# A change to a kernel

A Trainium2 kernel in Tile. Each change is traced through the code before it is run; then its result is given, and at the end why.

## The inputs

From the reference program:

~~~python
D_MODEL = 1024
BATCH = 1
SEQ = 512
DEPTH = 1
D_MIX = D_MODEL
DIFF_WIDTH = D_MIX // 2
DIFF_HEADS = 4
DIFF_QK_DIM = 64
DIFF_V_DIM = DIFF_WIDTH // DIFF_HEADS
NSA_WIDTH = D_MIX - DIFF_WIDTH
NSA_HEADS = 8
NSA_HEAD_DIM = NSA_WIDTH // NSA_HEADS
NSA_KV_HEADS = 2
NSA_GROUP = NSA_HEADS // NSA_KV_HEADS
CMP_BLOCK = 32
CMP_STRIDE = 16
CMP_HIDDEN = 256
SEL_BLOCK = 64
SEL_TOPK = 8
N_LOCAL_BLOCKS = 2
FORCE_BONUS = 1000.0
WINDOW = 512
Q_BLOCK = 128
SEL_Q_BLOCK = 32
RMS_EPS = 1e-6
NEG_BIG = -1e30
COL_DIFF_Q = DIFF_HEADS * 2 * DIFF_QK_DIM
COL_DIFF_K = DIFF_HEADS * 2 * DIFF_QK_DIM
COL_DIFF_V = DIFF_WIDTH
COL_DIFF_Z = DIFF_WIDTH
COL_NSA_Q = NSA_WIDTH
COL_NSA_KV = 6 * NSA_KV_HEADS * NSA_HEAD_DIM
COL_NSA_Z = NSA_WIDTH
COL_NSA_GATE = 3 * NSA_HEADS
IN_COLS = COL_DIFF_Q + COL_DIFF_K + COL_DIFF_V + COL_DIFF_Z + COL_NSA_Q + COL_NSA_KV + COL_NSA_Z + COL_NSA_GATE
D_CONV = 512
CONV_K = 3
N_HEADS = 8
HEAD_DIM = 64
D_ATTN = N_HEADS * HEAD_DIM
N_IDX_HEADS = 8
def setup_inputs(seed=0):
    out = dict(first_inputs(seed))
    for name, value in second_inputs(seed + 1).items():
        if name != "x":
            out[name + "_2"] = value
    return out
def setup_inputs(seed=0):
    import zlib
    import numpy as np
    out = dict(_drawn_inputs(seed))
    spreads = {}
    factors = {'norm_g': 2.673,
     'diff_q_norm_g': 4.71,
     'diff_k_norm_g': 5.756,
     'diff_lambda_q1': 34.09,
     'diff_lambda_k2': 3.112,
     'diff_subln_g': 4.824,
     'nsa_q_norm_g': 8.0,
     'nsa_k_norm_g': 8.0,
     'cmp_pos': 3.667,
     'cmp_b1': 8.0,
     'g_mix_2': 2.696,
     'b_gate_2': 8.0,
     'g_ffn_2': 11.792,
     'g_final_2': 7.745,
     'rel_bias_2': 3.434}
    for name, (base, spread) in spreads.items():
        noise = np.random.default_rng([zlib.crc32(name.encode()), seed]).standard_normal(out[name].shape)
        drawn = base * np.exp(spread * noise) if base else spread * noise
        out[name] = __import__('jax').numpy.asarray(drawn.astype(out[name].dtype))
    for name, factor in factors.items():
        out[name] = (out[name] * factor).astype(out[name].dtype)
    return out
~~~

## The kernel

This version passes the check below. Parts that the changes do not touch are left out, as marked.

~~~python
import contextlib
import heapq
import math
import concourse.bass as bass
import concourse.tile as tile
from concourse import mybir
from concourse.masks import make_identity
F32 = mybir.dt.float32
F32R = mybir.dt.float32r
AF = mybir.ActivationFunctionType
OP = mybir.AluOpType
AX = mybir.AxisListType.X
P = 128
T = 512
NT = 4
D = 1024
EPS = 1e-6
NEG = -1e30
TAKEN = -3e38
D_FF = 2816
# ... lines 21 to 27 stand in the diff
CMPAT = 1
ORDER = "dk0 dQ0 kvc dv0 nQ0:01 nkv0:01 dz nkv1 nz nQ1 dQ1 dk1 dv1"
POOL = {"s": 3, "d": 0, "n": 1, "i": 2, "t": 3, "b": 1, "f": 1}
WARM = 24
XP = 2
SPLITS = 3000
BOTH = 0
TAIL = {"d": 1, "n": 0, "b": 2, "c": 0}
BUFS = {"k8": 13, "k4": 13, "k2": 19, "kh": 4, "sm": 28}
def span(i):
    return (i + 1) * P
class Kernel:
    def __init__(self, tc, pool, psum, dram, h):
        self.tc = tc
        self.nc = tc.nc
        self.pool = pool
        self.psum = psum
        self.dram = dram
        self.h = h
        self.clock = 0.0
        self.pending = []
        self.tails = []
        self.serial = 0
        self.queue = []
        self.after = None
        self.busy = False
        self.done = set()
        self.units = []
        self.raws = {}
        self.parts = {}
        self.loaded = 0
        self.split = 0
        self.taken = 0
        self.phase = "s"
        self.credit = 0.0
        self.filling = False
    def t(self, cls, shape, dt=F32, name="w"):
        return self.pool.tile(shape, dt, name=name, tag=cls, bufs=BUFS[cls])
    def const(self, shape, name, dt=F32):
        return self.pool.tile(shape, dt, name=name, tag="c_" + name, bufs=1)
    def ps(self, shape, dt=F32, name="ps"):
        return self.psum.tile(shape, dt, name=name, tag="ps", bufs=8)
    def spend(self, ns):
        self.clock += ns
# ... lines 72 to 74 left out
        while self.pending and self.pending[0][0] <= self.clock:
# ... lines 76 to 80 left out
    def defer(self, ns, fn, tag=None):
        heapq.heappush(self.pending, (self.clock + ns, self.serial, tag, fn))
        self.serial += 1
    def flush(self, tag=None):
        was, self.busy = self.busy, True
        while True:
            due = [e for e in self.pending if tag is None or e[2] == tag]
            if not due:
                break
            e = min(due, key=lambda e: e[:2])
            self.pending.remove(e)
            heapq.heapify(self.pending)
            e[3]()
        self.busy = was
    def drain(self, tag=None):
        while any(tag is None or e[2] == tag for e in self.pending):
            if not self.step():
                self.advance()
    def dense(self, tag, gen):
        self.queue.append((tag, gen, self.after))
    def step(self):
        while self.queue:
            tag, gen, after = self.queue[0]
            if after is not None and after not in self.done:
                return False
            try:
                next(gen)
                return True
            except StopIteration:
                self.queue.pop(0)
                self.done.add(tag)
        return False
    def later(self, fn, keep):
        self.tails.append(fn)
        while len(self.tails) > keep:
            self.tails.pop(0)()
        return fn
    def settle(self, fn=None):
        while self.tails if fn is None else fn in self.tails:
            self.tails.pop(0)()
    def fill(self, ns):
        self.credit = min(self.credit + ns, ns + 1300)
        while self.credit > 0 and self.queue:
            self.filling = True
            went = self.step()
            self.filling = False
            if not went:
                break
    def ensure(self, *tags):
        for tag in tags:
            while tag not in self.done:
                assert self.step() or tag in self.done, tag
            self.drain(tag) if DRAIN else self.flush(tag)
# ... lines 134 to 140 left out
    def mm3(self, out, a, b, start, stop):
        (ah, al), (bh, bl) = a, b
        self.mm(out, ah, bh, start, False)
        self.mm(out, ah, bl, False, False)
        self.mm(out, al, bh, False, stop)
    def tr(self, out, in_, ident):
        self.nc.tensor.transpose(out, in_, ident)
        self.cost = getattr(self, "cost", 0.0) + (56.0 if in_.dtype == F32R else 109.0)
    def tick(self):
        c, self.cost = getattr(self, "cost", 0.0), 0.0
        if self.filling and not self.busy:
            self.credit -= c
        self.spend(c)
    def unit(self, srcs, nk, n, cls="k4", ns=5160.0):
        self.units.append((srcs, nk, n, cls, ns))
    def _load(self):
        srcs, nk, n, cls, _ = self.units[self.loaded]
        raw = self.t(cls, [P, nk, n], F32, "raw")
        for c0, ap in srcs:
            self.nc.sync.dma_start(raw[:, :, c0:c0 + ap.shape[-1]], ap)
        self.raws[self.loaded] = raw
        self.loaded += 1
    def _split(self):
        _, nk, n, cls, _ = self.units[self.split]
        raw = self.raws.pop(self.split)
        hi = self.t(cls, [P, nk, n], F32R, "whi")
        lo = self.t(cls, [P, nk, n], F32R, "wlo")
        self.nc.scalar.copy(hi, raw)
        every = POOL[self.phase]
        (self.nc.gpsimd if every and self.split % every == 0 else self.nc.vector).tensor_tensor(
            lo, raw, hi.bitcast(F32), op=OP.subtract)
        self.parts[self.split] = (hi, lo)
        self.split += 1
    def prefetch(self, ahead):
        while self.loaded < min(max(self.taken, self.split) + ahead, len(self.units)):
            self._load()
    def take(self):
        j = self.taken
        self.taken += 1
        self.prefetch(RAWS)
        while self.split < len(self.units) and (
                self.split <= j or sum(u[4] for u in self.units[j + 1:self.split]) < SPLITS):
            if self.split >= self.loaded:
                if self.split > j:
                    break
                self._load()
            self._split()
            self.prefetch(RAWS)
        return self.parts.pop(j)
def krows(w, k0, nk, c0, n):
    return w[k0 * P:(k0 + nk) * P, c0:c0 + n].rearrange("(k p) n -> p k n", p=P)
def parts_of(total, step):
    out, k = [], 0
    while k < total:
        out.append((k, min(step, total - k)))
        k += step
    return out
# ... lines 198 to 203 left out
def build(tc, pool, psum, dram, h):
    nc = tc.nc
    K = Kernel(tc, pool, psum, dram, h)
    t, ps, defer, tick = K.t, K.ps, K.defer, K.tick
    V, A, G = nc.vector, nc.scalar, nc.gpsimd
    x = h["x"][0]
    w_in, w_out = h["w_in"][0], h["w_out"][0]
    w_in2, w_out2 = h["w_in_2"][0], h["w_out_2"][0]
    wa, wb = h["w_branch_a_2"][0], h["w_branch_b_2"][0]
    wg, wu, wd = h["w_ffn_gate_2"][0], h["w_ffn_up_2"][0], h["w_ffn_down_2"][0]
    cw1 = h["cmp_w1"][0]
    out = h["out"][0]
    class Lazy(dict):
        def __missing__(self, name):
            self[name] = MAKE[name]()
            return self[name]
    S, MAKE = Lazy(), {}
    def copy(eng, o, i):
        if eng is A:
            A.copy(o, i)
        else:
            eng.tensor_copy(o, i)
    def sm(n=8, name="s"):
        return t("sm", [P, n], F32, name)
    def f32(ap):
# ... lines 229 to 241 stand in the diff
        def gen():
            banks = None
            for pi, (k0, nk) in enumerate(parts):
                wh, wl = K.take()
                if banks is None:
                    banks = [ps([P, per, n], name="acc") for _ in range(NT // per)]
                last = pi == len(parts) - 1
                for tt in range(NT):
                    a, bank = tt % per, banks[tt // per]
                    for k in range(nk):
                        K.mm3(bank[:, a, :], lhs(k0 + k, tt), (wh[:, k, :], wl[:, k, :]),
                              pi == 0 and k == 0 and a == 0, last and k == nk - 1)
                    if last and a == per - 1:
                        evac(tt - a, per, bank)
                    tick()
                    yield
                for piece in beside:
                    piece.step()
                    yield
        K.dense(tag, gen())
    def gen_i(tag, rhs, w, tiles, evac, nk=8, base=0):
        per = 8 // nk
        groups = [tiles[a:a + per] for a in range(0, len(tiles), per)]
        for grp in groups:
            c0 = base + grp[0] * P
            K.unit([(0, krows(w, 0, nk, c0, P * len(grp)))], nk, P * len(grp))
        def gen():
            for grp in groups:
                wh, wl = K.take()
                for gi, m in enumerate(grp):
                    o = ps([P, T], name="acc")
                    for k in range(nk):
                        a = (wh[:, k, gi * P:(gi + 1) * P], wl[:, k, gi * P:(gi + 1) * P])
                        K.mm3(o, a, rhs(k), k == 0, k == nk - 1)
                        if k % 2 and k < nk - 1:
                            tick()
                            yield
                    evac(m, o)
                    tick()
                    yield
        K.dense(tag, gen())
    def gen_tt(tag, lhs, w, nk, evac, per=1, cls="k4"):
        blocks = parts_of(nk, per)
        for k0, n in blocks:
            K.unit([(0, krows(w[0], w[1] + k0, n, 0, D))], n, D, cls)
        def gen():
            held = [K.take() for _ in blocks]
            for tt in range(NT):
                banks = [ps([P, T], name="acc") for _ in range(2)]
                for c in range(2):
                    s = slice(c * T, (c + 1) * T)
                    for (k0, n), (wh, wl) in zip(blocks, held):
                        for k in range(n):
                            K.mm3(banks[c], lhs(k0 + k, tt), (wh[:, k, s], wl[:, k, s]),
                                  k0 + k == 0, k0 + k == nk - 1)
                    tick()
                    yield
                evac(tt, banks)
                tick()
                yield
        K.dense(tag, gen())
    def rms_rows(halves, gB, both=False):
        ss, r = sm(2), sm(1)
        xn = [t("k2", [P, T], F32, "xn") for _ in range(2)]
        for c, a in enumerate(halves):
            junk = t("k2", [P, T], F32, "junk")
            A.activation(junk, a, AF.Square, scale=1.0 / 32.0, accum_out=ss[:, c:c + 1])
        if both:
            (G if both == 2 else V).tensor_tensor(xn[1], halves[1], gB[:, T:], op=OP.mult)
        G.tensor_scalar(r, ss[:, 0:1], ss[:, 1:2], EPS, op0=OP.add, op1=OP.add)
        G.tensor_tensor(r, r, mhalf, op=OP.pow)
        V.scalar_tensor_tensor(xn[0], halves[0], r, gB[:, :T], op0=OP.mult, op1=OP.mult)
        if both:
            A.activation(xn[1], xn[1], AF.Copy, scale=r)
        else:
            V.scalar_tensor_tensor(xn[1], halves[1], r, gB[:, T:], op0=OP.mult, op1=OP.mult)
        return xn
    def new_hT():
        return [[t("k8", [P, 4, T], F32R, "hT") for _ in range(2)] for _ in range(2)]
    def put_hT(xn, tt, hT):
        for b in range(2):
            pt = ps([P, 4, P], name="pt")
            for k in range(4):
                K.tr(pt[:, k, :], xn[b][:, k * P:(k + 1) * P], identF)
            s = slice(tt * P, (tt + 1) * P)
            A.copy(hT[0][b][:, :, s], pt)
            V.tensor_sub(hT[1][b][:, :, s], pt, f32(hT[0][b][:, :, s]))
        tick()
    def lhs_of(name):
        def f(k, tt):
            a = S[name]
            if K.pending:
                K.flush((name, tt))
            s = slice(tt * P, (tt + 1) * P)
            return a[0][k // 4][:, k % 4, s], a[1][k // 4][:, k % 4, s]
        return f
    def rhs_of(name):
        def f(k):
            a = S[name]
            for tt in range(NT if K.pending else 0):
                K.flush((name, tt))
            return a[0][k // 4][:, k % 4, :], a[1][k // 4][:, k % 4, :]
        return f
    xin = [t("k4", [P, D], F32, "xt") for _ in range(NT)]
    gB1 = t("k4", [P, D], F32, "gB")
    def x_load(tt):
        for c in range(XP):
            a = slice(c * D // XP, (c + 1) * D // XP)
# ... lines 350 to 355 left out
    identF = K.const([P, P], "identF")
    make_identity(nc, identF)
    warm = ps([P, P], name="warm")
    for _ in range(WARM):
# ... lines 360 to 393 left out
        for c, nm in enumerate(("q1", "k1", "q2", "k2")):
# ... lines 395 to 404 left out
        V.tensor_scalar(maskc, dist, 0.0, NEG, op0=OP.is_gt, op1=OP.mult)
# ... lines 406 to 408 left out
        V.tensor_scalar(cmask, cmask, 0.0, NEG, op0=OP.is_gt, op1=OP.mult)
        V.tensor_scalar(rowok, rowok, 31.0, None, op0=OP.is_ge)
        pv = ps([P, NV], name="pt")
# ... lines 412 to 439 left out
        A.activation(sq, view, AF.Square, scale=0.125)
# ... lines 441 to 446 left out
    def cls(n):
# ... lines 448 to 460 left out
    def heads_T(src, n, t0, put, wait, tag):
        def go():
            for a in range(n):
                for eng, dst, srcs in put(a):
                    pt = ps([P, len(srcs), P], F32R, name="pt")
# ... lines 466 to 469 left out
        defer(wait, go, tag)
    def q_evac(dst, qrow, extra=None):
        def evac(t0, n, bank):
# ... lines 473 to 486 left out
    def dk_evac(u):
        def evac(t0, n, bank):
            view = bank.rearrange("p a (c d) -> p (a c) d", d=64)
            r = head_rms(view, 8)
            R = t("k2", [P, 8, 64], F32, "R")
# ... lines 492 to 502 left out
    def dv_evac(u):
        def evac(t0, n, bank):
# ... lines 505 to 511 left out
        V.tensor_scalar(ex, ex, 1.0, None, op0=OP.add)
        V.reciprocal(gates[:, tt, :], ex)
    def softmax_rows(sc, bias, scale, n, z):
        p = t("k2", [P, T], F32, "p")
        nm = sm(1)
        V.tensor_tensor_reduce(out=p[:, :n], in0=sc[:, :n], in1=bias, scale=-scale, scalar=3e38,
                               op0=OP.add, op1=OP.min, accum_out=nm)
# ... lines 519 to 523 left out
    def probs_T(p, i, PT):
        pt = ps([P, i + 1, P], name="pt")
# ... lines 526 to 531 left out
        for src, (dh, dl) in pieces:
# ... lines 533 to 570 left out
    def diff_head(hd, fill):
        u, c0 = hd // 2, 2 * (hd % 2)
# ... lines 573 to 585 left out
                pr = ps([P, 4], name="pt")
# ... lines 587 to 595 left out
                    rb = ps([P, 4, P], name="pt")
# ... lines 597 to 640 left out
        for nm in ("dQ%d", "dKd%d", "dKl%d", "nQ%d", "nK%d"):
            MAKE[nm % u] = lambda: t("k8", [P, 4, T], F32R, "qk")
        MAKE["dV%d" % u] = lambda: t("k8", [P, 2, 4, 256], F32R, "dV")
    for nm in ("dz", "nz"):
        MAKE[nm] = lambda: t("k8", [P, 4, T], F32, "z")
    def z_evac(name, m0):
        def evac(m, o):
# ... lines 648 to 651 left out
    def nkv_evac(g):
        MAKE["nV%d" % g] = nv_make
        def evac(t0, n, bank):
            kv = bank.rearrange("p a (b v d) -> p (a b) v d", v=2, d=64)
            r = head_rms(kv[:, :, 0, :], 4)
            R = t("k2", [P, 2, 2, 64], F32, "R")
# ... lines 658 to 697 left out
    class Compress:
        def __init__(self, v):
            self.v, self.loaded, self.k0 = v, 0, 0
        def load(self):
            if self.loaded < 16:
                K.unit([(0, krows(cw1[self.v], self.loaded, 4, 0, 256))], 4, 256, ns=860.0)
                self.loaded += 4
        def step(self):
            k0, v = self.k0, self.v
            if k0 >= 16:
                return
            if k0 == 0:
                K.flush("cmp")
                self.bank = ps([P, 256], name="acc")
            wh, wl = K.take()
            At = S["At%d" % v]
            for k in range(4):
                a = At[:, k0 + k].rearrange("p l c -> p (l c)")
                K.mm(self.bank, a, wh[:, k, :], k0 + k == 0, False)
                K.mm(self.bank, a, wl[:, k, :], False, k0 + k == 15)
            self.k0 += 4
            if self.k0 == 16:
                H = t("k2", [P, 256], F32, "H")
                A.copy(H, self.bank)
                def go():
                    pt = ps([P, 2, P], name="pt")
                    hid = t("kh", [P, 2, 64], F32, "hid")
                    tmp = t("kh", [P, 2, 64], F32, "tmp")
                    for k in range(2):
                        K.tr(pt[:, k, :], H[:, k * P:(k + 1) * P], identF)
                    for k in range(2):
                        A.activation(tmp[:, k, :], pt[:, k, 0:64], AF.Identity,
                                     bias=vec[:, 29 + 2 * v + k:30 + 2 * v + k])
                    V.tensor_add(hid, pt[:, :, 64:P], tmp)
                    S["hid%d" % v] = hid
                    tick()
                    if v:
                        defer(LAG["hid"], cmp_finish, "hid")
                defer(LAG["hid"], go, "hid")
            tick()
# ... lines 738 to 741 left out
            pr = ps([64, 64], name="pt")
# ... lines 743 to 757 left out
                    pk = ps([P, 64], name="pt")
# ... lines 759 to 777 left out
    def cmp_attention(g):
        st = {}
        def rows(tt):
# ... lines 781 to 785 left out
            nm, z = sm(4), sm(4)
# ... lines 787 to 815 left out
    def nsa_pair(j, fill, beside=None):
        g = j // 2
        st = {}
        def finish(item):
# ... lines 820 to 825 left out
            def close():
                second = "og" in st
                if "rows%d" % g not in K.done or second and "nz" not in K.done:
                    return defer(1000, close, "nsa")
                K.flush("pc%d" % g)
                K.flush("vb")
                for c in range(2):
                    K.mm(o, S["VB"][:, hd, :], S["PC%d" % g][c], False, c == 1)
                tick()
                if not second:
                    st["og"] = t("k2", [P, T], F32, "og")
                og = st["og"]
                fold(og[64 * e:64 * e + 64], o)
                if second:
                    G.tensor_tensor(og, og, silu("nz")[:, j, :], op=OP.mult)
                    A.copy(S["oTn"][0][:, j, :], og)
                    V.tensor_sub(S["oTn"][1][:, j, :], og, f32(S["oTn"][0][:, j, :]))
# ... lines 843 to 896 left out
    def add_X(c0):
        def evac(t0, n, bank):
            xs = S["X"][c0 // T][:, t0:t0 + n, c0 % T:c0 % T + 256]
            V.tensor_tensor(xs, bank, xs, op=OP.add)
        return evac
    def add_rows(tt, banks):
        halves = []
        for c in range(2):
            xs = S["X"][c][:, tt, :]
            V.tensor_tensor(xs, banks[c], xs, op=OP.add)
            halves.append(xs)
        return halves
# ... lines 909 to 912 left out
    for nm in ("g_mix_2", "g_ffn_2", "g_final_2"):
        MAKE[nm] = lambda nm=nm: gain(nm)
    def next_norm(gname, tag, store=None):
        def evac(tt, banks):
            halves = add_rows(tt, banks)
            if store is not None:
                store(tt, halves)
            xn = rms_rows(halves, S[gname])
            defer(LAG["h"], lambda: put_hT(xn, tt, S[tag]), (tag, tt))
        return evac
    kv_cols = [[(2816 + 128 * b + 64 * g, 64) for b in range(4)] for g in range(2)]
    cmp = [Compress(v) for v in range(2)]
    makers = {
# ... lines 926 to 929 left out
        "dQ1": lambda **a: gen_ii("dQ1", hT1, w_in, [(256, 256)], 256, quads, q_evac("dQ1", 1), **a),
        "dk1": lambda **a: gen_ii("dk1", hT1, w_in, [(768, 256)], 256, quads, dk_evac(1), **a),
        "kvc": lambda **a: gen_i("kvc", hR1, w_in, [20, 21], cmp_evac),
        "dv1": lambda **a: gen_ii("dv1", hT1, w_in, [(1280, 256)], 256, quads, dv_evac(1), **a),
        "nkv0": lambda **a: gen_ii("nkv0", hT1, w_in, kv_cols[0], 256, quads, nkv_evac(0), **a),
        "nQ0": lambda **a: gen_ii("nQ0", hT1, w_in, [(2048, 256)], 256, quads, q_evac("nQ0", 2), **a),
        "nz": lambda **a: gen_i("nz", hR1, w_in, [26, 27, 28, 29], z_evac("nz", 26)),
        "nkv1": lambda **a: gen_ii("nkv1", hT1, w_in, kv_cols[1], 256, quads, nkv_evac(1), **a),
        "nQ1": lambda **a: gen_ii("nQ1", hT1, w_in, [(2304, 256)], 256, quads, q_evac("nQ1", 3), **a),
    }
    for nm in ORDER.split():
        nm, _, b = nm.partition(":")
        makers[nm](**({"beside": [cmp[int(v)] for v in b]} if b else {}))
# ... lines 943 to 945 left out
    K.after, nm, k0 = ends[early]
    for c0 in range(0, D, 256):
        gen_ii("%s%d" % (nm, c0), pair_lhs(nm), w_out, [(c0, 256)], 256, [(0, 4)], add_X(c0), wr=k0)
    K.after, nm, k0 = ends[final]
    gen_tt("wo", pair_lhs(nm), (w_out, k0), 4, next_norm("g_mix_2", "h2", X_store))
    MAKE["h2"] = new_hT
    h2l, h2r = lhs_of("h2"), rhs_of("h2")
    iws = K.const([P, NT, 8], "iws")
    for u in range(2):
        for nm in ("iQ%d", "bQ%d"):
            MAKE[nm % u] = lambda: t("k8", [P, 4, T], F32R, "qk")
    for nm in ("iK", "bK"):
        MAKE[nm] = lambda: t("k4", [P, 2, T], F32R, "bK")
    def bv_make():
        return t("k2", [P, 4, P], F32R, "bV")
    MAKE["bV"] = bv_make
    def i_evac(u):
        def evac(tt, n, bank):
            qs = pair_split(bank[:, 0, 0:256].rearrange("p (c d) -> p c d", d=64), 4)
            heads_T(None, 1, tt, lambda a: [(A, S["iQ%d" % u], [qs[:, c] for c in range(4)])], LAG["i"], "idx")
            if u == 0:
                kh, kl = dup_split(bank[:, :, 256:320], 1)
                heads_T(None, 1, tt, lambda a: [(V, S["iK"], [kh[:, 0], kl[:, 0]])], LAG["i"], "idx")
            else:
                A.activation(iws[:, tt, :], bank[:, 0, 256:264], AF.Copy, scale=8 ** -0.5 * 64 ** -0.5)
        return evac
    def bq_evac(u):
        def evac(tt, n, bank):
            src = bank[:, 0, 0:256].rearrange("p (c d) -> p c d", d=64)
            qs = t("k2", [P, 4, 2, 64], F32R, "qs")
            A.activation(qs[:, :, 0, :], src, AF.Copy, scale=0.125)
            V.scalar_tensor_tensor(qs[:, :, 1, :], src, 0.125, f32(qs[:, :, 0, :]), op0=OP.mult, op1=OP.subtract)
            heads_T(None, 1, tt, lambda a: [(A, S["bQ%d" % u], [qs[:, c] for c in range(4)])], LAG["i"], "bq")
            if u == 0:
                kh, kl = dup_split(bank[:, :, 256:320], 1)
                heads_T(None, 1, tt, lambda a: [(V, S["bK"], [kh[:, 0], kl[:, 0]])], LAG["i"], "bq")
            else:
                v = S["bV"]
                A.copy(v[:, tt, 0:64], bank[:, 0, 256:320])
                V.tensor_sub(v[:, tt, 64:P], bank[:, 0, 256:320], f32(v[:, tt, 0:64]))
        return evac
    MAKE["yc"] = lambda: [t("k8", [P, 4, T], F32R, "yc") for _ in range(2)]
    for c in range(4):
        MAKE["sg%d" % c] = lambda: t("k8", [P, 4, T], F32, "sg")
    def conv_evac(m, o):
        kind, c = m // 4, m % 4
        if kind == 1:
            S["cc"] = t("k2", [P, T], F32, "cc")
            A.copy(S["cc"], o)
        elif kind == 2:
            u = t("k2", [P, T], F32, "cu")
            V.tensor_tensor(u, o, S["cc"], op=OP.mult)
            y = t("k2", [P, T], F32, "cy")
            w = [vec[:, 16 + 4 * k + c:17 + 4 * k + c] for k in range(3)]
            A.activation(y, u, AF.Copy, scale=w[2])
            V.scalar_tensor_tensor(y[:, 1:], u[:, :T - 1], w[1], y[:, 1:], op0=OP.mult, op1=OP.add)
            V.scalar_tensor_tensor(y[:, 2:], u[:, :T - 2], w[0], y[:, 2:], op0=OP.mult, op1=OP.add)
            S["cy"] = y
        else:
            y = S["cy"]
            V.tensor_tensor(y, o, y, op=OP.mult)
            yh, yl = [a[:, c, :] for a in S["yc"]]
            A.copy(yh, y)
            V.tensor_sub(yl, y, f32(yh))
    def gate_evac(m, o):
        sg = S["sg%d" % (m // 4)][:, m % 4, :]
        if m < 8:
            S["sig"] = A.activation(sg, o, AF.Sigmoid, bias=vec[:, m:m + 1]).ins
        else:
            A.copy(sg, o)
    def ya_evac(m, o):
        sg = S["sg%d" % (m // 4)][:, m % 4, :]
        V.tensor_tensor(sg, o, sg, op=OP.mult)
    MAKE["m"] = lambda: [[t("k8", [P, 4, T], F32R, "mg") for _ in range(2)] for _ in range(2)]
    def yb_evac(m, o):
        mg = t("k2", [P, T], F32, "mg1")
        V.tensor_tensor(mg, o, S["sg%d" % (2 + m // 4)][:, m % 4, :], op=OP.mult)
        G.tensor_tensor(mg, mg, S["sg%d" % (m // 4)][:, m % 4, :], op=OP.add)
        mh, ml = [a[m // 4][:, m % 4, :] for a in S["m"]]
        A.copy(mh, mg)
        V.tensor_sub(ml, mg, f32(mh))
    def rhs4(name):
        def f(k):
            return S[name][0][:, k, :], S[name][1][:, k, :]
        return f
    K.after = None
    gen_ii("idx0", h2l, w_in2, [(2176, 256), (2688, 64)], 320, thirds, i_evac(0), packed=False)
    gen_ii("idx1", h2l, w_in2, [(2432, 256), (2752, 8)], 264, thirds, i_evac(1), packed=False)
    gen_ii("bq0", h2l, w_in2, [(1536, 256), (2048, 64)], 320, thirds, bq_evac(0), packed=False)
    gen_ii("bq1", h2l, w_in2, [(1792, 256), (2112, 64)], 320, thirds, bq_evac(1), packed=False)
    gen_i("conv", h2r, w_in2, [4, 8, 0, 5, 9, 1, 6, 10, 2, 7, 11, 3], conv_evac)
    gen_i("ga", h2r, w_in2, list(range(8)), gate_evac, base=2760)
    gen_i("ya", rhs4("yc"), wa, list(range(8)), ya_evac, nk=4)
    gen_i("gb", h2r, w_in2, list(range(8, 16)), gate_evac, base=2760)
    K.after = "dsa"
    MAKE["at"] = lambda: [t("k8", [P, 4, T], F32R, "at") for _ in range(2)]
    gen_i("yb", rhs4("at"), wb, list(range(8)), yb_evac, nk=4)
# ... lines 1043 to 1115 stand in the diff
    x_load(3)
    K.prefetch(3)
    for tt in range(NT):
        halves = [xin[tt][:, 0:T], xin[tt][:, T:D]]
        xn = rms_rows(halves, gB1, BOTH)
        if tt == 0:
            K._split()
        put_hT(xn, tt, S["hT"])
        if tt:
            K.step()
    constants()
    K.ensure("dQ0", "dk0")
    def compressed(g):
        if g == 0:
            K.ensure(*[b.split(":")[0] for b in ORDER.split() if ":" in b])
            K.drain("hid")
            K.drain("kc")
        rows = cmp_attention(g)
        for tt in range(NT):
            rows(tt)
            K.fill(FILL["c%d" % g])
        K.done.add("rows%d" % g)
# ... lines 1138 to 1140 left out
    for job in jobs:
        kind, c = job[0], int(job[1])
        K.ensure(*needs.get(job, ()))
        K.phase = kind
# ... lines 1145 to 1150 left out
        elif left == []:
            left = None
            K.ensure(early + "z")
            if early == "d":
                K.ensure("dv1")
            K.flush(ends[early][0])
            K.done.add(ends[early][0])
    K.drain()
    K.done.add(ends[final][0])
    K.ensure("wo")
    def index_scores(i, fill):
        n = span(i)
        acc = t("k2", [P, T], F32, "acc")
        for hd in range(8):
            sc = scores(S["iQ%d" % (hd // 4)][:, hd % 4, i * P:(i + 1) * P], S["iK"][:, 0], S["iK"][:, 1], n)
            r = t("k2", [P, T], F32, "r")
            A.activation(r[:, :n], sc, AF.Relu)
            V.scalar_tensor_tensor(acc[:, :n], r[:, :n], iws[:, i, hd:hd + 1],
                                   maskc[:, T - n:] if hd == 0 else acc[:, :n], op0=OP.mult, op1=OP.add)
            tick()
            K.fill(fill)
        return acc
    def top_mask(i, acc, fill):
        n = span(i)
        for _ in range(16):
            m8 = sm(8)
            V.max(m8, acc[:, :n])
            V.match_replace(acc[:, :n], m8, acc[:, :n], TAKEN)
            K.fill(fill)
        V.tensor_scalar(S["M"][:, i - 1, :n], acc[:, :n], TAKEN, NEG, op0=OP.not_equal, op1=OP.mult)
    MAKE["M"] = lambda: t("k8", [P, 3, T], F32, "M")
    dsa_steps = [(hd, i) for hd in range(8) for i in range(NT)]
    bias = {}
    def dsa_bias(k):
# ... lines 1185 to 1188 left out
        if i == 0:
            S["tb"] = t("k2", [P, T], F32, "tb")
            nc.sync.dma_start(S["tb"], bass.AP(tensor=rel_all.tensor, offset=rel_all.offset + hd * P * 640 + 127,
                                               ap=[[639, P], [1, T]]))
        bias[k] = t("k2", [P, T], F32, "bm")
        G.tensor_tensor(bias[k][:, :n], S["tb"][:, T - n:],
                        maskc[:, T - n:] if i == 0 else S["M"][:, i - 1, :n], op=OP.add)
    def dsa_head(hd, fill):
        st = {}
        def finish():
            e = hd % 2
            o = ps([P, T], name="o")
            pv_pair(o, st["PT"], lambda kt: S["bV"][:, kt, :], True, True)
            if e == 0:
                S["ob"] = t("k2", [P, T], F32, "ob")
            fold(S["ob"][64 * e:64 * e + 64], o)
            if e:
                S["last"] = A.copy(S["at"][0][:, hd // 2, :], S["ob"]).ins
                V.tensor_sub(S["at"][1][:, hd // 2, :], S["ob"], f32(S["at"][0][:, hd // 2, :]))
        for i in range(NT):
            n = span(i)
            enter()
            k = NT * hd + i
# ... lines 1212 to 1214 left out
            with tc.issue_after(S["sig"]):
                p = softmax_rows(sc, bias.pop(k)[:, :n], 1.0, n, z)
            def tail(z=z, p=p, n=n):
                V.reciprocal(z, z)
                G.tensor_scalar(p[:, :n], p[:, :n], z, 1.0, op0=OP.mult, op1=OP.mult)
            K.later(tail, TAIL["b"])
            def go(i=i, p=p, tail=tail):
# ... lines 1222 to 1226 left out
                if i == NT - 1:
                    defer(LAG2, finish)
            defer(LAG1, go)
            tick()
            K.fill(fill)
    K.phase = "i"
    K.ensure("idx0", "idx1")
    relative_rows()
    for i in range(1, NT):
        S["acc%d" % i] = index_scores(i, FILL["i"])
    K.ensure("bq0", "bq1")
    K.phase = "t"
    for i in range(1, NT):
        top_mask(i, S.pop("acc%d" % i), FILL["t"])
    K.ensure("ga", "ya")
    K.phase = "b"
    for k in range(AHEAD):
        dsa_bias(k)
    for hd in range(8):
        dsa_head(hd, FILL["b"])
    K.drain()
    K.ensure("gb")
    with tc.issue_after(S["last"]):
        for m in range(8, 16):
            sg = S["sg%d" % (m // 4)][:, m % 4, :]
# ... lines 1252 to 1257 stand in the diff
    "diff_lambda_k2", "diff_subln_g", "nsa_q_norm_g", "nsa_k_norm_g", "cmp_pos", "cmp_w1", "cmp_b1", "cmp_w2",
    "w_out", "g_mix_2", "w_in_2", "b_gate_2", "conv_w_2", "w_branch_a_2", "w_branch_b_2", "w_out_2", "rel_bias_2",
    "g_ffn_2", "w_ffn_gate_2", "w_ffn_up_2", "w_ffn_down_2", "g_final_2",
]
def emit(tc, h, stage="all"):
    with tc.tile_pool(name="sb", bufs=1) as pool, \
            tc.tile_pool(name="ps", bufs=1, space=bass.MemoryType.PSUM) as psum, \
            tc.tile_pool(name="dr", bufs=1, space=bass.MemoryType.DRAM) as dram, \
            contextlib.nullcontext():
        build(tc, pool, psum, dram, h)
def kernel(**inputs):
    import numpy as np
    import concourse.bacc as bacc
    from concourse.bass_utils import run_bass_kernel_spmd
    nc = bacc.Bacc("TRN2", target_bir_lowering=False, num_devices=1)
    arrays, h = {}, {}
    for name in NAMES:
        a = np.ascontiguousarray(inputs[name])
        arrays["in_" + name] = a
        h[name] = nc.dram_tensor("in_" + name, a.shape, mybir.dt.from_np(a.dtype), kind="ExternalInput").ap()
    h["out"] = nc.dram_tensor("out_0", (1, T, D), F32, kind="ExternalOutput").ap()
# ... lines 1279 to 1282 left out
~~~

## The check

Each version is built for the chip and then run in the instruction-level simulator with its race detector on. The run must end, and the outputs must be finite and agree with the reference within bounds. A version can fail by a data race, a semaphore race, a deadlock, NaN or inf, wrong values, a read of memory that it has not written, or a refusal by the build. The simulator fills memory that was never written with NaN and refuses most reads of bytes that still belong to an earlier tile. Tile gives a tile its slot at its first write; tiles of one tag take their slots in the order in which the code first writes them, while other ready work may be reordered; a deadlock over slots is found when the kernel is built.

## Change 1, to the kernel above

~~~diff
--- before.py
+++ after.py
@@ -21,7 +21,7 @@
 LAG1, LAG2, DEPTH, AHEAD = 12000, 4000, 8, 2
 LAG = {"hid": 6000, "qr": 7500, "kr": 4000, "q": 6000, "k": 11000, "nk": 9500, "i": 6500, "h": 8000, "pc": 7500, "od": 4000, "or": 3000}
 FILL = {"b": 900, "c0": 1200, "c1": 2800, "d0": 2000, "d1": 2000, "d2": 500, "d3": 100, "i": 1100, "n0": 1000, "n1": 600, "n2": 1000, "n3": 5100, "t": 1900}
-HALVES = 2
+WAHEAD, LOADS, DNS = 3, 6, 4000.0
 RAWS = 2
 SEQ = "d0 d1 n0 n1 n2 d2 d3 n3"
 DRAIN = True
@@ -229,13 +229,13 @@
         return ap.bitcast(F32)
     def bcast(ap, n):
         return bass.AP(tensor=ap.tensor, offset=ap.offset, ap=[[0, P]] + list(ap.ap))
-    def gen_ii(tag, lhs, w, cols, n, parts, evac, packed=True, wr=None, beside=()):
+    def gen_ii(tag, lhs, w, cols, n, parts, evac, packed=True, wr=None, beside=(), cls="k4", ns=5160.0):
         for k0, nk in parts:
             srcs, c = [], 0
             for c0, m in cols:
                 srcs.append((c, krows(w, (wr or 0) + k0, nk, c0, m)))
                 c += m
-            K.unit(srcs, nk, n)
+            K.unit(srcs, nk, n, cls, ns)
             for piece in beside:
                 piece.load()
         per = 2 if packed else 1
@@ -1043,73 +1043,171 @@
     for c0 in range(0, D, 256):
         gen_ii("wo2%d" % c0, lhs_of("m"), w_out2, [(c0, 256)], 256, [(0, 4)], add_X(c0))
     m_lhs = lhs_of("m")
-    gen_tt("wo2", lambda k, tt: m_lhs(k + 4, tt), (w_out2, 4), 4, next_norm("g_ffn_2", "h3"))
-    MAKE["h3"] = new_hT
+    gen_tt("wo2", lambda k, tt: m_lhs(k + 4, tt), (w_out2, 4), 4, lambda tt, banks: rows_evac(tt, banks))
     K.after = None
-    h3r = rhs_of("h3")
+    doubles = list(range(11))
     chunks = [(0, 2)] + [(f, 4) for f in range(2, 22, 4)]
     def final_evac(tt, banks):
         halves = add_rows(tt, banks)
         o = rms_rows(halves, S["g_final_2"], True)
         for c in range(2):
             nc.sync.dma_start(out[tt * P:(tt + 1) * P, c * T:(c + 1) * T], o[c])
-    def gen_gu(tag, f0, nf):
-        for f in range(f0, f0 + nf):
-            for w in (wg, wu):
-                K.unit([(0, krows(w, 0, 8, f * P, P))], 8, P)
-        def close(f, banks, act):
-            sg = t("k2", [P, T], F32, "sl")
-            A.activation(sg, banks[0], AF.Silu)
-            V.tensor_tensor(sg, banks[1], sg, op=OP.mult)
-            A.copy(act[0][:, f, :], sg)
-            V.tensor_sub(act[1][:, f, :], sg, f32(act[0][:, f, :]))
-        def first(banks, ws):
-            for c in range(2):
-                s = slice(c * 256, (c + 1) * 256)
-                for o, (wh, wl) in zip(banks, ws):
-                    for k in range(8):
-                        h = [a[k // 4][:, k % 4, s] for a in S["h3"]]
-                        K.mm3(o[:, s], (wh[:, k, :], wl[:, k, :]), h, k == 0 and c == 0, k == 7)
-                        if k == 3:
-                            tick()
-                            yield
-                if c == 0:
-                    for tt in range(NT):
-                        K.flush(("h3", tt))
-        def gen():
-            act = [t("k8", [P, 4, T], F32R, "act") for _ in range(2)]
-            S["act%d" % f0] = act
-            start = 0
-            if f0 == 0:
-                start = HALVES
-                ws = [K.take() for _ in range(2 * start)]
-                banks = [ps([P, T], name="acc") for _ in ws]
-                for tt in range(2):
-                    K.flush(("h3", tt))
-                yield from first(banks, ws)
-                for f in range(start):
-                    close(f, banks[2 * f:2 * f + 2], act)
-            for f in range(start, nf):
-                banks = []
-                for _ in range(2):
-                    wh, wl = K.take()
-                    o = ps([P, T], name="acc")
-                    banks.append(o)
-                    for k in range(8):
-                        K.mm3(o, (wh[:, k, :], wl[:, k, :]), h3r(k), k == 0, k == 7)
-                        if k % 2:
-                            tick()
-                            yield
-                close(f, banks, act)
-        K.dense(tag, gen())
+    def act_make():
+        return [t("k8", [P, 4, T], F32R, "act") for _ in range(2)]
     for f0, nf in chunks:
-        gen_gu("gu%d" % f0, f0, nf)
+        MAKE["act%d" % f0] = act_make
         lhs = pair_lhs("act%d" % f0)
+        K.after = "full%d" % f0
         if f0 + nf < 22:
             for c0 in range(0, D, 256):
-                gen_ii("dn%d_%d" % (f0, c0), lhs, wd, [(c0, 256)], 256, [(0, nf)], add_X(c0), wr=f0)
+                gen_ii("dn%d_%d" % (f0, c0), lhs, wd, [(c0, 256)], 256, parts_of(nf, 2), add_X(c0), wr=f0,
+                       cls="k2", ns=DNS)
         else:
             gen_tt("dn", lhs, (wd, f0), nf, final_evac)
+    def split_of(src, eng, name):
+        hi, lo = t("k4", [P, 4, 256], F32R, name + "h"), t("k4", [P, 4, 256], F32R, name + "l")
+        A.copy(hi, src)
+        eng.tensor_tensor(lo, src, f32(hi), op=OP.subtract)
+        return hi, lo
+    class Pair:
+        def __init__(self, d):
+            self.d, self.w, self.b, self.raw = d, {}, {}, None
+            self.prepared = 0
+        def load(self):
+            if self.raw is None:
+                self.raw = {}
+                for nm, w, k0 in (("11", wg, 0), ("21", wg, 4), ("12", wu, 0), ("22", wu, 4)):
+                    r = self.raw[nm] = t("k4", [P, 4, 256], F32, "raw")
+                    nc.sync.dma_start(r, krows(w, k0, 4, self.d * 256, 256))
+        def prepare(self, upto):
+            steps = ("1", "2", "6", "5", "7", "4", "3")
+            self.load()
+            R = self.raw
+            while self.prepared <= upto and self.prepared < 7:
+                n = steps[self.prepared]
+                if n == "1":
+                    src = R["11"]
+                elif n == "2":
+                    src = R["21"]
+                elif n == "6":
+                    self.t1, self.t2 = [t("k4", [P, 4, 256], F32, "sum") for _ in range(2)]
+                    V.tensor_tensor(self.t1, R["12"], R["11"], op=OP.subtract)
+                    V.tensor_tensor(self.t2, R["22"], self.t1, op=OP.subtract)
+                    src = self.t2
+                elif n == "5":
+                    src = self.t1
+                elif n == "7":
+                    V.tensor_tensor(R["12"], R["12"], R["22"], op=OP.subtract)
+                    src = R["12"]
+                elif n == "4":
+                    V.tensor_tensor(R["21"], R["21"], self.t2, op=OP.subtract)
+                    src = R["21"]
+                else:
+                    src = R["22"]
+                self.w[n] = split_of(src, V, "w")
+                self.prepared += 1
+        def product(self, n, bank, first):
+            wh, wl = self.w.pop(n)
+            a = S["hA" + {"1": "11", "2": "12", "3": "S4", "4": "22", "5": "S1", "6": "S2", "7": "S3"}[n]]
+            for f in range(2):
+                for k in range(4):
+                    s = slice(f * P, (f + 1) * P)
+                    K.mm3(bank[:, f, :], (wh[:, k, s], wl[:, k, s]), (a[:, 0, k, :], a[:, 1, k, :]),
+                          first and f == 0 and k == 0, True)
+            tick()
+        def keep(self, bank):
+            s = t("k2", [P, 2, 256], F32, "part")
+            A.copy(s, bank)
+            return s
+        def add(self, bank, part):
+            s = t("k2", [P, 2, 256], F32, "gu")
+            V.tensor_tensor(s, bank, part, op=OP.add)
+            return s
+        def close(self, c, gate, up):
+            f0 = next(a for a, n in chunks if a <= 2 * self.d < a + n)
+            act, r = S["act%d" % f0], 2 * self.d - f0
+            sg = gate if c == 0 else t("k2", [P, 2, 256], F32, "sl")
+            A.activation(sg, gate, AF.Silu)
+            V.tensor_tensor(sg, up, sg, op=OP.mult)
+            hi, lo = [a[:, r:r + 2, c * 256:(c + 1) * 256] for a in act]
+            A.copy(hi, sg)
+            V.tensor_sub(lo, sg, f32(hi))
+        def step(self, n):
+            b = self.b
+            if n in "125":
+                b[n] = ps([P, 2, 256], name="acc")
+                self.product(n, b[n], True)
+            if n == "1":
+                self.p1 = self.keep(b["1"])
+            elif n == "2":
+                self.gate0 = self.add(b["2"], self.p1)
+            elif n == "6":
+                self.product(n, b["1"], False)
+                self.u2 = self.keep(b["1"])
+            elif n == "7":
+                self.product(n, b["1"], False)
+                u3 = self.keep(b["1"])
+                self.up1 = self.add(b["5"], u3)
+            elif n == "4":
+                self.product(n, b["1"], False)
+                self.close(1, b["1"], self.up1)
+            elif n == "3":
+                self.product(n, b["5"], False)
+                self.close(0, self.gate0, self.add(b["5"], self.u2))
+    for nm in ("11", "12", "22", "S1", "S2", "S3", "S4"):
+        MAKE["hA" + nm] = lambda: t("k8", [P, 2, 4, 256], F32R, "hA")
+    rows3 = {}
+    def put_hA(tt):
+        xn, c = rows3[tt], tt % 2
+        if tt < 2:
+            blocks = [("11", xn[0]), ("12", xn[1])]
+        else:
+            x0 = rows3[c]
+            s = [t("k2", [P, T], F32, "xs") for _ in range(4)]
+            V.tensor_tensor(s[0], xn[0], xn[1], op=OP.add)
+            V.tensor_tensor(s[1], s[0], x0[0], op=OP.subtract)
+            V.tensor_tensor(s[2], xn[0], x0[0], op=OP.subtract)
+            V.tensor_tensor(s[3], x0[1], s[1], op=OP.subtract)
+            blocks = [("S2", s[1]), ("S1", s[0]), ("S3", s[2]), ("22", xn[1]), ("S4", s[3])]
+        for nm, src in blocks:
+            pt = ps([P, 4, P], name="pt")
+            for k in range(4):
+                K.tr(pt[:, k, :], src[:, k * P:(k + 1) * P], identF)
+            hi, lo = [S["hA" + nm][:, a, :, c * P:(c + 1) * P] for a in range(2)]
+            A.copy(hi, pt)
+            V.tensor_sub(lo, pt, f32(hi))
+            tick()
+    def rows_evac(tt, banks):
+        rows3[tt] = rms_rows(add_rows(tt, banks), S["g_ffn_2"])
+        defer(LAG["h"], lambda: put_hA(tt), ("h3", tt))
+    def feed_forward():
+        pairs = [Pair(d) for d in doubles]
+        plan = [(0, "1"), (0, "2"), (1, "1"), (1, "2"), (0, "6"), (0, "5"), (0, "7"), (1, "6"), (0, "4"), (0, "3"),
+                (1, "5"), (1, "7"), (2, "1"), (1, "4"), (1, "3")]
+        for d in doubles[2:]:
+            plan += [(d, n) for n in "2657"] + ([(d + 1, "1")] if d + 1 < 11 else []) + [(d, "4"), (d, "3")]
+        need = [(d, "1265743".index(n)) for d, n in plan]
+        start, lead = plan.index((0, "3")) + 1, plan.index((2, "3")) + 1
+        due = [0.0] * start + [16.0 * (j + 1 - start) / (lead - start) for j in range(start, lead)]
+        due += [16.0 + 16.0 * (j + 1 - lead) / 7 for j in range(lead, len(plan))]
+        pairs[0].load()
+        for tt in range(2):
+            K.flush(("h3", tt))
+        went = 0
+        for j, (d, n) in enumerate(plan):
+            for a in range(j, min(j + WAHEAD, len(plan))):
+                pairs[need[a][0]].prepare(need[a][1])
+            for a in range(j, min(j + LOADS, len(plan))):
+                pairs[plan[a][0]].load()
+            if n not in "12":
+                for tt in range(2, NT):
+                    K.flush(("h3", tt))
+            pairs[d].step(n)
+            if n == "3":
+                K.done.update("full%d" % f0 for f0, nf in chunks if f0 + nf == 2 * d + 2 and d < 10)
+            while went < int(due[j] + 1e-6) and K.step():
+                went += 1
+        K.done.add("full18")
     K.prefetch(1)
     x_load(2)
     K.prefetch(2)
@@ -1252,6 +1350,8 @@
             A.activation(sg, sg, AF.Sigmoid, bias=vec[:, m:m + 1])
     K.done.add("dsa")
     K.phase = "f"
+    K.ensure("wo2")
+    feed_forward()
     K.ensure("dn")
 NAMES = [
     "x", "norm_g", "w_in", "diff_q_norm_g", "diff_k_norm_g", "diff_lambda_q1", "diff_lambda_k1", "diff_lambda_q2",
~~~

### Trace

1. The diff, hunk by hunk.
- Constants: `HALVES` becomes `WAHEAD, LOADS, DNS = 3, 6, 4000.0`.
- `gen_ii`: gains `cls` and `ns`, passed to `K.unit`.
- `wo2` now evacuates through `rows_evac`. `h3` and `gen_gu` go.
- Down units of all chunks but the last become `cls="k2"` in parts of two; all are gated by `K.after = "full%d" % f0`. Act tiles move to `MAKE`.
- `Pair`: k4 raws, sums and splits; three PSUM banks; k2 partial sums. It forms a seven-product scheme.
- `put_hA`/`rows_evac`: seven k8 tiles `[P, 2, 4, 256]`, k2 rows kept in `rows3`.
- `feed_forward`: the plan and its interleaving with the queue.
- Tail: `K.ensure("wo2")`, `feed_forward()`, `K.ensure("dn")`.

2. Algebra. Call the token halves and K halves A11, A12, A21, A22; B11, B21 are gate, B12, B22 are up. `put_hA` gives S1 = A21+A22, S2 = S1−A11, S3 = A21−A11, S4 = A12−S2. `prepare` gives T1 = B12−B11, T2 = B22−T1, "7" = B12−B22, "4" = B21−T2.
- Bank 1 holds P1, then P1+P6, then +P7, then +P4. The signs of S3 and of "7" are both reversed against the textbook, so P7 is unchanged; "4" is negated, so adding replaces subtracting, giving A21·B11+A22·B21, the second-half gate.
- `self.up1 = self.add(b["5"], u3)` is P5+U3, the second-half up.
- Finally `b["5"]` holds P5+P3, and adding `u2` gives A11·B12+A12·B22. `gate0` is P2+P1.
All four outputs come out right, and `close(1, ...)`/`close(0, ...)` write the matching token halves.

3. In-place updates. Does `R["12"]` or `R["21"]` change too early? "6" reads `R["12"]` before "7" overwrites it; "2" splits `R["21"]` before "4" overwrites it; `R["22"]` is unchanged until "3". The `steps` tuple equals `"1265743"`, which `need` indexes, so the order is fixed.

4. PSUM bits. `[P, 2, 256]` fp32 is 2048 bytes, one bank. `first and f == 0 and k == 0` clears the bank once. The Trainium skill's PSUM page says that a matmul without the first flag overwrites where the bit is clear and adds where it is set, so f=1 starts cleanly and products 6, 7, 4 and 3 add to their partial sums. Every third matmul passes stop True; that page says the last flag has no observable effect and that a synchronised read in mid-group is allowed. The reading copies are ordered by tile dependencies. On the chip, adding after a stop is therefore sound.

5. Operand legality. `add` takes one PSUM and one SBUF input. In `close`, `up` and `sg` are in SBUF. GpSimd gets only SBUF (`_split`, `r`). Stationary `[P,128]`, moving `[P,256]`, output `[P,256]` agree. The last raw load takes columns 2560 to 2816, the end of `D_FF`.

6. k8, 13 slots. The definition of X is left out; its indexing suggests two tiles of 8 KiB. During `wo2`: X 2, m 4, hA up to 7, total 13. During the feed-forward: X 2, hA 7, two act pairs 4, total 13. Can a third act pair be needed? Chunk 0 takes 4 generators × 4 steps = 16, done at (2,"3"). `act6` is first written at (3,"4"), later. Chunk 2 takes 32 steps; at (4,"3") `due` is 16+32 = 48, so it is finished; `act10` starts at (5,"4"). Two pairs at most.

7. k4, 13 slots, with `WAHEAD` 3. j=0 writes raw0 4, w1 2, w2 2, raw1 4, w1' 2: that is 14. Is this a deadlock? Product (0,"1") needs only w1 and hA11 and returns 2, and other ready work may be reordered past the waiting write. At j=2 `t1`, `t2` and w6 bring the count to 13 after (1,"1") returns its two, with raw 11 also returned.
At j=4, 12 are live and w7 needs 2; (0,"6") must return w6, and it waits for `put_hA(2)` and `put_hA(3)`. Those first-write no k4 tile, so no cycle.
At j=5, w6' waits for (0,"5"), whose weights are ready. At j=7, 11 live plus raw2 4 is 15; (1,"6") returns 2, which makes 13.

8. k4, middle trip. At (d−1,"3"): raws of d 3, `t1`/`t2` 2, w3, w2, w6 6, total 11, then four raws of d+1 make 15. Product (d−1,"3") returns two, giving 13; (d,"2") already has its weights and returns two more. At the end, the `dn` raws reach k4 only near (10,"7"), when few pair tiles remain. The waiting writes always have an independent product to release them.

9. k2, 19 slots. The last `wo2` take leaves one split down unit (2) and two raws (2). `rows3` holds 8. `put_hA(2)` adds four `s` tiles: 16. Afterwards rows 0 and 2 are released. In the steady state about seven weight tiles and seven partial sums are live. Tight, but within 19.

10. PSUM tag, 8 slots. Down units hold two banks across parts; the pairs hold b1, b5, transiently b2, and the next b1; at most about six. `put_hA` takes one `pt` at a time. It fits.

11. Unit order and queue gating. `K.take` serves units in declared order; after `wo2` only down units remain, since pairs load their own raws. `step` returns False while `full0` is absent, and `ensure("wo2")` then meets `tag in self.done`. `full0` is set at (0,"3"), `full2` at (2,"3"), `full14` at (8,"3"), `full18` after the loop. Steps total 16+4·32 = 144, `due` ends at 141, and `ensure("dn")` runs the rest. No assertion is reached.

12. First reads. Could (0,"1") read hA11 half-written? `K.flush(("h3", tt))` for tt 0 and 1 precedes it and fills both 128-column halves; for every product outside "12" tt 2 and 3 are flushed first, filling S1 to S4 and 22. Act blocks are complete before their `full` tag.

13. Weighing. The riskiest new access is the k4 allocation in steps 7 and 8, where the code order asks for up to 15 slots; the line that closes it is `wh, wl = self.w.pop(n)` in `product`, whose weights are already split and which returns slots without any waiting k4 tile. What remains is k8 at exactly 13, with the definition of X unseen, and k2 at 16 of 19. No printed line leads to a failure; the forecast is a pass, with a slot deadlock as the main alternative.

Verdict before the run: it passes the check (chance of passing: 77 in 100).

### Result

The version passed the check. It also gave the right result on a Trainium2 chip.

## Why change 1 passed

A near version read memory that it had not written, or went out of bounds:

~~~text
RuntimeError: Attempt to read data for sbuf tensor act_8553 (id: 1347) accessed memory that's potentially conflicting with
  - mg_7943 (line 65, 
~~~

From that version to this one:

~~~diff
--- before.py
+++ after.py
@@ -1058,4 +1058,5 @@
         MAKE["act%d" % f0] = act_make
         lhs = pair_lhs("act%d" % f0)
+        K.after = "full%d" % f0
         if f0 + nf < 22:
             for c0 in range(0, D, 256):
@@ -1203,7 +1204,9 @@
                     K.flush(("h3", tt))
             pairs[d].step(n)
-            while went < int(due[j] + 1e-6) and K.queue[0][0] != "dn":
-                assert K.step()
+            if n == "3":
+                K.done.update("full%d" % f0 for f0, nf in chunks if f0 + nf == 2 * d + 2 and d < 10)
+            while went < int(due[j] + 1e-6) and K.step():
                 went += 1
+        K.done.add("full18")
     K.prefetch(1)
     x_load(2)
~~~

The place most easily broken is the hand-over from `wo2` to the down projection. `step()` does not return when a generator ends: after `self.queue.pop(0)` and `self.done.add(tag)` its `while self.queue:` goes on to the next generator. So the `K.ensure("wo2")` that finishes `wo2` also tries `dn0_0`, before `feed_forward()` has written any act tile.

In this version `K.after = "full%d" % f0` gives that entry the gate `full0`, `step()` returns False, and `assert self.step() or tag in self.done` holds because `wo2` is done. The tag `full0` is added only after `pairs[0].step("3")`, when both `close` calls of pair 0 have written act0. Each later tag likewise follows the last pair of its chunk.

The near version kept `K.after = None` there. `dn0_0` could run its first trip within `K.ensure("wo2")`, reading an act tile with no earlier write. The message fits: a read of `act_8553` meets bytes of `mg_7943`, a k8 tile of `m`, which `wo2` reads. That act_8553 is a tile of act0 is likely; the message does not say so, and `pair_lhs` is not printed. The rule, that most reads of bytes still another tile's are refused, comes from the check and the message.

The trace in hindsight. The forecast was right. Step 11 decided it: `step` returns False while `full0` is absent, and `ensure("wo2")` passes through `tag in self.done`. It did not say that without the gate the same call would start `dn0_0`, and step 13 named the k4 slots as the riskiest point instead. The counts hold: 77 plan entries, 144 gated steps, 141 reached by `due`, k4 at 15 then 13 at j=7. Step 6 rested on the unseen definition of X, and step 9's steady count was approximate. The pass settles both doubts: the build found no slot deadlock in k8, k4 or k2.

To carry over. When a queued generator's input is now written by code outside the queue, check whether the call that finishes the previous entry also starts the next, and that a gate tag is added only after the last write of that input.
